# A change to a kernel

A Trainium2 kernel in Tile for eight cores. Each change is traced through the code before it is run; then its result is given, and at the end why.

## The inputs

From the reference program:

~~~python
D_MODEL = 1024
BATCH = 1
SEQ = 2048
DEPTH = 1
CHUNK = 64
Q_BLOCK = 128
MIX_WIDTH = D_MODEL
DIFF_WIDTH = MIX_WIDTH // 2
HGRN_WIDTH = MIX_WIDTH - DIFF_WIDTH
DIFF_HEAD_DIM = 64
DIFF_HEADS = DIFF_WIDTH // (2 * DIFF_HEAD_DIM)
HGRN_EXPAND = 128
HGRN_HEADS = HGRN_WIDTH // HGRN_EXPAND
HGRN_DK = HGRN_EXPAND
HGRN_DV = HGRN_WIDTH // HGRN_HEADS
D_FF = ((8 * D_MODEL + 3 * 256 - 1) // (3 * 256)) * 256
NORM_EPS = 1e-6
IN_WIDTHS = (
    2 * DIFF_HEADS * DIFF_HEAD_DIM,
    2 * DIFF_HEADS * DIFF_HEAD_DIM,
    DIFF_HEADS * 2 * DIFF_HEAD_DIM,
    HGRN_HEADS * HGRN_DK,
    HGRN_HEADS * HGRN_DK,
    HGRN_HEADS * HGRN_DV,
    HGRN_HEADS * HGRN_DV,
)
D_IN = sum(IN_WIDTHS)
SPLIT_POINTS = tuple(int(v) for v in np.cumsum(IN_WIDTHS)[:-1])
kernel_name = "hymba_diffattn_hgrn2_trunk"
_drawn_inputs = setup_float32
def setup_float32(seed: int = 0) -> dict:
    key = jax.random.key(0)
    ks = jax.random.split(key, 17)
    def normal(k, shape, scale):
        return jax.random.normal(k, shape, jnp.float32) * scale
    return {
        "x": normal(ks[0], (BATCH, SEQ, D_MODEL), 1.0),
        "attn_norm_g": 1.0 + normal(ks[1], (DEPTH, D_MODEL), 0.02),
        "w_in": normal(ks[2], (DEPTH, D_MODEL, D_IN), D_MODEL ** -0.5),
        "q_norm_g": 1.0 + normal(ks[3], (DEPTH, DIFF_HEAD_DIM), 0.02),
        "k_norm_g": 1.0 + normal(ks[4], (DEPTH, DIFF_HEAD_DIM), 0.02),
        "lambda_q1": normal(ks[5], (DEPTH, DIFF_HEAD_DIM), 0.1),
        "lambda_k1": normal(ks[6], (DEPTH, DIFF_HEAD_DIM), 0.1),
        "lambda_q2": normal(ks[7], (DEPTH, DIFF_HEAD_DIM), 0.1),
        "lambda_k2": normal(ks[8], (DEPTH, DIFF_HEAD_DIM), 0.1),
        "subln_g": 1.0 + normal(ks[9], (DEPTH, 2 * DIFF_HEAD_DIM), 0.02),
        "lower_bounds": normal(ks[10], (DEPTH, HGRN_HEADS * HGRN_DK), 0.1),
        "hgrn_norm_g": 1.0 + normal(ks[11], (DEPTH, HGRN_DV), 0.02),
        "w_out": normal(ks[12], (DEPTH, MIX_WIDTH, D_MODEL), MIX_WIDTH ** -0.5),
        "ffn_norm_g": 1.0 + normal(ks[13], (DEPTH, D_MODEL), 0.02),
        "w_gate": normal(ks[14], (DEPTH, D_MODEL, D_FF), D_MODEL ** -0.5),
        "w_up": normal(ks[15], (DEPTH, D_MODEL, D_FF), D_MODEL ** -0.5),
        "w_down": normal(ks[16], (DEPTH, D_FF, D_MODEL), D_FF ** -0.5),
    }
def setup_float32(seed=0):
    import zlib
    import numpy as np
    out = dict(_drawn_inputs(seed))
    spreads = {}
    factors = {'q_norm_g': 4.432,
     'k_norm_g': 5.52,
     'lambda_q1': 8.0,
     'lambda_k2': 2.952,
     'subln_g': 4.934,
     'hgrn_norm_g': 6.869,
     'ffn_norm_g': 4.325}
    for name, (base, spread) in spreads.items():
        noise = np.random.default_rng([zlib.crc32(name.encode()), seed]).standard_normal(out[name].shape)
        drawn = base * np.exp(spread * noise) if base else spread * noise
        out[name] = __import__('jax').numpy.asarray(drawn.astype(out[name].dtype))
    for name, factor in factors.items():
        out[name] = (out[name] * factor).astype(out[name].dtype)
    return out
def setup_inputs():
    return {k: jnp.asarray(v).astype(jnp.bfloat16) for k, v in setup_float32(0).items()}
~~~

## The kernel

This version passes the check below. Parts that the changes do not touch are left out, as marked.

~~~python
import math
import numpy as np
import ml_dtypes
from concourse import mybir
import concourse.bass as bass
AF = mybir.ActivationFunctionType
ALU = mybir.AluOpType
AX = mybir.AxisListType
BF = mybir.dt.bfloat16
F16 = mybir.dt.float16
F32 = mybir.dt.float32
U16 = mybir.dt.uint16
EPS = 1e-6
BIG = 30000.0
GROUPS = [list(range(8))]
def input_shard_spec():
    return {"x": (None, ("core_a", "core_b", "hbm"), None)}
def _tables():
    s = np.arange(128)[:, None]
    t = np.arange(128)[None, :]
    def level(m):
        return (s // (2 * m) == t // (2 * m)) & (s % (2 * m) < m) & (t % (2 * m) >= m)
# ... lines 23 to 49 left out
def kernel(tc, ins, outs):
    nc = tc.nc
    out = outs[0]
    T = {k: nc.inline_tensor(v, name="tab_" + k) for k, v in _tables().items()}
    W_WO, W_WG, W_R1, W_T, W_R3, W_M = 0, 16384, 61440, 106496, 118784, 163840
    A_X, A_HT = W_M, W_M + 4096
    A_KA, A_QA, A_VA = W_M + 8192, W_M + 16384, W_M + 20480
    A_Z = W_M + 24640 + 32
    A_Z = (A_Z + 31) // 32 * 32
    A_MIX = A_HT
    with (
        tc.tile_pool(name="const", bufs=1) as cp,
        tc.tile_pool(name="small", bufs=4) as sp,
        tc.tile_pool(name="map", bufs=1) as mp,
        tc.tile_pool(name="ps", bufs=1, space=bass.MemoryType.PSUM) as pp,
    ):
        def ring(tag, bufs):
            return lambda shape, dt=F32: pp.tile(shape, dt, name=tag, tag=tag, bufs=bufs)
        s1_, s2_, po_, mm, hg_ = ring("s1", 2), ring("s2", 2), ring("po", 2), ring("mm", 1), ring("hg", 1)
        turn = [0]
        def st(shape, dt=F32):
            turn[0] += 1
            return (s1_ if turn[0] % 2 else s2_)(shape, dt)
        def dep(inst, on):
            tc.add_manual_dep(inst.ins, on.ins.name, mybir.DependencyInfo(mybir.DependencyClass.Sync, mybir.DependencyReason.DATA),
                              reason="queue order")
        def behind(inst, on):
            tc.add_manual_dep(inst.ins, on.ins.name, mybir.DependencyInfo(mybir.DependencyClass.NoSync, mybir.DependencyReason.DATA),
                              reason="issue order")
        def at(shape, dt, off, name):
            return mp.tile(shape, dt, name=name, offset=off)
        chain = []
        def wload(dst, src, after=None):
            d = nc.sync.dma_start(out=dst, in_=src)
            if len(chain) >= 3:
                dep(d, chain[-3])
            if after is not None:
                dep(d, after)
            chain.append(d)
        onesb = cp.tile([128, 128], BF, name="onesb")
        nc.vector.memset(onesb[:], 1.0)
        zb = cp.tile([128, 512], BF, name="zb")
        nc.vector.memset(zb[:], 0.0)
        wp = st([128, 512])
        for _ in range(12):
# ... lines 95 to 98 left out
        nc.sync.dma_start(out=xt[:, 1], in_=xd[:, 1])
        nc.scalar.preload_act_table_set("natural_log_exp_and_others")
        def cload(name, shape, dt, src, eng=None):
            t = cp.tile(shape, dt, name=name)
            (eng or nc.gpsimd).dma_start(out=t[:], in_=src)
            return t
        idh = cload("idh", [128, 128], F16, T["idh"][:], nc.scalar)
        ag = cload("ag", [128, 8], BF, ins["attn_norm_g"][0].rearrange("(k p) -> p k", p=128), nc.scalar)
        wid = ins["w_in"][0].rearrange("(k p) e -> p k e", p=128)
        NQ, NK, NV, NQR, NF, NI, NG = range(7)
        slot = {}
        order = [NK, NQ, NV, NQR, NG, NF, NI]
        for i, n in enumerate(order):
            w = at([128, 8, 512], BF, W_R1 + i * 8192, f"win{n}")
            for hf in range(2):
                wload(w[:, hf * 4:hf * 4 + 4], wid[:, hf * 4:hf * 4 + 4, n * 512:(n + 1) * 512])
            slot[n] = w
        KA = at([128, 2, 2048], F16, A_KA, "KA")
        QA = at([128, 2, 1024], F16, A_QA, "QA")
        pk = cload("pk", [128, 1024], U16, T["pk"][:], nc.scalar)
        blk, idb, nidh, m0 = (pk[:, i * 128:(i + 1) * 128].bitcast(d) for i, d in enumerate([BF, BF, F16, BF]))
        mk = pk[:, 512:1024].rearrange("p (l n) -> p l n", l=4)
        qg = cp.tile([128, 1], BF, name="qg")
        kg = cp.tile([128, 1], BF, name="kg")
        for g, n in ((kg, "k_norm_g"), (qg, "q_norm_g")):
            for j in range(2):
                nc.gpsimd.dma_start(out=g[j * 64:j * 64 + 64, :], in_=ins[n][0].rearrange("(p o) -> p o", o=1))
        lamv = cp.tile([128, 4, 64], BF, name="lamv")
        for i, n in enumerate(["lambda_q1", "lambda_q2", "lambda_k1", "lambda_k2"]):
# ... lines 128 to 130 left out
        fg = cload("fg", [128, 8], BF, ins["ffn_norm_g"][0].rearrange("(k p) -> p k", p=128))
        pid = nc.gpsimd.partition_id()
        wt = cp.tile([128, 72], F32, name="wt")
        nc.gpsimd.dma_start(out=wt[:], in_=T["wt"][bass.ds(pid, 1), :].to_broadcast([128, 72]))
        VA = at([128, 16, 130], BF, A_VA, "VA")
        eps64 = cp.tile([128, 1], F32, name="eps64")
        nc.vector.memset(eps64[:], 64 * EPS)
        eps = cp.tile([128, 1], F32, name="eps")
        nc.vector.memset(eps[:], EPS)
        scm = cp.tile([128, 4, 256], BF, name="scm")
        nc.gpsimd.memset(scm[:], 1.0)
        nc.gpsimd.memset(scm[:, :, 0:1], 0.0)
        agf = cp.tile([128, 8], F32, name="agf")
        nc.scalar.copy(agf[:], ag[:])
        hT = at([128, 8, 256], F16, A_HT, "hT")
        for t in range(2):
            junk = at([128, 1024], BF, W_R3 + t * 2048, f"junk{t}")
            xn = at([128, 1024], F16, W_R3 + 4096 + t * 2048, f"xn{t}")
            ss = sp.tile([128, 1], F32, name="ss")
            nc.scalar.activation(junk[:], xt[:, t], AF.Square, accum_out=ss[:])
            ln = sp.tile([128, 1], F32, name="ln")
            nc.scalar.activation(ln[:], ss[:], AF.Ln, scale=1.0 / 1024, bias=eps[:])
            rs = sp.tile([128, 1], F32, name="rs")
# ... lines 154 to 163 left out
        kgf = cp.tile([128, 1], F32, name="kgf")
        qgf = cp.tile([128, 1], F32, name="qgf")
# ... lines 166 to 171 left out
        nc.gpsimd.dma_start(out=QA[64:81], in_=T["qa"][:])
        def projT(n, half):
            if n == NK:
                return kps[half]
            ps = st([128, 2, 256])
            for m in range(2):
                c = (half * 2 + m) * 128
                for k in range(8):
                    nc.tensor.matmul(ps[:, m], slot[n][:, k, c:c + 128], hT[:, k], start=(k == 0), stop=(k == 7))
            return ps
        def projN(n, t):
            ps = st([128, 512])
            for k in range(8):
                nc.tensor.matmul(ps[:], hT[:, k, t * 128:(t + 1) * 128], slot[n][:, k], start=(k == 0), stop=(k == 7))
            return ps
# ... lines 187 to 197 left out
        nc.gpsimd.memset(vsrc[:, :, :, 128:130], 1.0)
        def qknorm(n, half, gvec):
            ps = projT(n, half)
            o = W_R3 + 8192 + ((half + (0 if n == NK else 2)) % 2) * 6144
# ... lines 202 to 213 left out
        for half in range(2):
# ... lines 215 to 219 left out
        for half in range(2):
# ... lines 221 to 223 left out
        with tc.issue_after(qlast.ins):
            lp = sp.tile([128, 2, 64], F32, name="lp", bufs=1)
            nc.vector.tensor_mul(lp[:], lamv[:, 0:2], lamv[:, 2:4])
            ls = sp.tile([128, 2], F32, name="ls")
            nc.vector.reduce_sum(ls[:], lp[:], axis=AX.X)
            le = sp.tile([128, 2], F32, name="le")
            lexp = nc.scalar.activation(le[:], ls[:], AF.Exp)
            nlam = cp.tile([128, 1], F32, name="nlam")
            lam_init = 0.8 - 0.6 * math.exp(-0.3 * 0)
            nc.vector.scalar_tensor_tensor(nlam[:], le[:, 1:2], -lam_init, le[:, 0:1], op0=ALU.add, op1=ALU.subtract)
            sgf = cp.tile([128, 1], F32, name="sgf")
            nc.vector.tensor_scalar(sgf[:], sg[:], 1.0 - lam_init, None, op0=ALU.mult)
            hgf = cp.tile([128, 1], F32, name="hgf")
            nc.vector.tensor_copy(hgf[:], hg[:])
        for t in range(2):
            ps = projN(NV, t)
            vv = vsrc[:].rearrange("p (h r) j n -> p h r j n", r=2)
            nc.vector.tensor_copy(vv[:, :, 0, t, 0:128], ps[:].rearrange("p (h n) -> p h n", h=4))
            nc.vector.tensor_copy(vv[:, :, 1, t, 0:128], vv[:, :, 0, t, 0:128])
        with tc.collective(replica_groups=GROUPS, shared_outs=[KA[0:64], QA[0:64], VA[:]], sems=3) as cc:
            ki = qi = 0
            for j in range(2):
                ki += cc.remote_dma_broadcast_einops(KA[0:64, j].rearrange("p (r n) -> p r n", r=8), ksrc[j * 64:j * 64 + 64],
                                                     remote_sem=cc.sems[0], rearrange="R p S n -> S p R n")
            for j in range(2):
                qi += cc.remote_dma_broadcast_einops(QA[0:64, j].rearrange("p (r n) -> p r n", r=8), qsrc[j * 64:j * 64 + 64],
                                                     remote_sem=cc.sems[1], rearrange="R p S n -> S p R n")
            vi = cc.remote_dma_broadcast_einops(VA[:].rearrange("p (r j) n -> p r (j n)", r=8), vsrc[:].rearrange("p s j n -> p s (j n)"),
                                                remote_sem=cc.sems[2], rearrange="R p S n -> S p R n")
            vsend = cc.last_trigger
            cc.wait_inc(cc.sems[0], ki, acquire=[KA[0:64]])
            cc.wait_inc(cc.sems[1], qi, acquire=[QA[0:64]])
            cc.wait_inc(cc.sems[2], vi, acquire=[VA[:]])
        wo = at([128, 8, 1024], BF, W_WO, "wo")
        wod = ins["w_out"][0].rearrange("(k p) e -> p k e", p=128)
        for k in range(0, 8, 2):
            wload(wo[:, k:k + 2], wod[:, k:k + 2], after=vsend if k == 0 else None)
        wg = at([128, 8, 2816], BF, W_WG, "wg")
        wgd = ins["w_gate"][0].rearrange("(k p) e -> p k e", p=128)
        for k in range(8):
            for hf in range(2):
                wload(wg[:, k, hf * 1408:(hf + 1) * 1408], wgd[:, k, hf * 1408:(hf + 1) * 1408])
        ET = mybir.EngineType
        order_guard = tc.manual_schedule(engines={ET.PE, ET.Activation, ET.DVE, ET.Pool})
        order_guard.__enter__()
        R = W_R3
        mixT = at([128, 8, 256], BF, A_MIX, "mixT")
        bc = at([128, 4, 256], F32, R, "bc")
        kh = at([128, 4, 256], BF, R + 20480, "kh")
        qh = at([128, 4, 256], BF, R + 22528, "qh")
        gT = at([128, 4, 256], BF, R + 24576, "gT")
        vh = at([128, 2, 512], BF, R + 26624, "vh")
        fa = at([128, 4, 256], F32, R + 28672, "fa")
        fb = at([128, 4, 256], F32, R + 32768, "fb")
        def fl(t):
            return t[:].rearrange("p a b -> p (a b)")
        for n, dst in ((NQR, qh), (NG, gT)):
            for half in range(2):
                ps = projT(n, half)
                nc.scalar.activation(dst[:, half * 2:half * 2 + 2], ps[:], AF.Silu)
        nc.scalar.preload_act_table_set("natural_log_exp_and_others")
        odT = at([128, 8, 128], BF, W_T + 8192, "odT")
        corder = [7, 6, 5, 4, 3, 2, 1, 0]
        s1q = [(c, pi, j) for c in corder for pi in range((c + 2) // 2) for j in range(2)]
        s2q = [(c, k0, j) for c in corder for k0 in range(0, 2 * c + 2, 4) for j in range(2)]
        T_ = dict(u=0, np=0)
        later, qa_tick, mpts, pos = {}, {}, {}, {}
        LEAD = 13
        def defer(n, fn):
            later.setdefault(T_["u"] + n, []).append(fn)
        def qcol(c):
            return slice(c * 128, (c + 1) * 128)
        def step1():
            c, pi, j = s1q.pop(0)
            n = 256 * (c + 1)
            parts = (n + 511) // 512
            k0 = pi * 512
            kn = min(512, n - k0)
            if (pi, j) == (0, 0):
                mpts[c] = sp.tile([128, 2, 4], F32, name="mpt")
            S = s1_([128, 512])
            nc.tensor.matmul(S[:, 0:kn], QA[:, j, qcol(c)], KA[:, j, k0:k0 + kn], start=True, stop=True)
            nc.vector.reduce_max(mpts[c][:, j, pi:pi + 1], S[:, 0:kn], axis=AX.X)
            if (pi, j) == (parts - 1, 1):
                mh = sp.tile([128, 2], F16, name="mh")
                nc.vector.reduce_max(mh[:], mpts[c][:, :, 0:parts], axis=AX.X)
                def fin():
                    pm = mm([128, 2, 128])
                    for jj in range(2):
                        nc.tensor.matmul(pm[64:65, jj], mh[:, jj:jj + 1], nidh, start=True, stop=True)
                    nc.scalar.copy(QA[64:65, :, qcol(c)], pm[64:65])
                    qa_tick[c] = T_["u"]
                defer(1, fin)
        def step2():
            c, k0, j = s2q.pop(0)
            nk = 2 * (c + 1)
            kn = min(4, nk - k0)
            S = s2_([128, 4, 128])
            P = at([128, 4, 128], BF, W_T + (T_["np"] % 8) * 1024, f"P{c}{j}{k0}")
            T_["np"] += 1
            for k in range(kn):
                kb = k0 + k
                nc.tensor.matmul(S[:, k], KA[:, j, kb * 128:(kb + 1) * 128], QA[:, j, qcol(c)], start=True, stop=True)
            nc.scalar.activation(P[:, 0:kn], S[:, 0:kn], AF.Exp)
            def pv():
                if (k0, j) == (0, 0):
                    pos[c] = po_([128, 2, 256])
                po = pos[c]
                for k in range(kn):
                    kb = k0 + k
                    nc.tensor.matmul(po[:, j, 0:130], P[:, k], VA[:, kb], start=(kb == 0 and j == 0), stop=(kb == nk - 1 and j == 1))
                if k0 + kn == nk and j == 1:
                    finish(c, po)
            defer(2, pv)
        def finish(c, po):
            r = sp.tile([128, 2], F32, name="r")
            c1 = sp.tile([128, 1], F32, name="c1")
            o0 = sp.tile([128, 128], F32, name="o0", bufs=2)
            od = sp.tile([128, 128], F32, name="od", bufs=2)
            jk = sp.tile([128, 128], BF, name="jk", bufs=2)
            ss = sp.tile([128, 1], F32, name="ss2")
            ln = sp.tile([128, 1], F32, name="ln2")
            rs = sp.tile([128, 1], F32, name="rs2")
            on = sp.tile([128, 128], BF, name="on", bufs=2)
            pts = []
            def a():
                nc.vector.reciprocal(r[:], po[:, :, 128])
                nc.vector.tensor_mul(c1[:], r[:, 1:2], nlam[:])
                nc.scalar.mul(o0[:], po[:, 0, 0:128], r[:, 0:1])
            def b():
                nc.vector.scalar_tensor_tensor(od[:], po[:, 1, 0:128], c1[:], o0[:], op0=ALU.mult, op1=ALU.add)
            def d():
                nc.scalar.activation(jk[:], od[:], AF.Square, accum_out=ss[:])
                nc.scalar.activation(ln[:], ss[:], AF.Ln, scale=1.0 / 128, bias=eps[:])
                nc.scalar.activation(rs[:], ln[:], AF.Exp, scale=-0.5)
            def e():
                nc.vector.tensor_scalar(on[:], od[:], rs[:], None, op0=ALU.mult)
            def f():
                pt = mm([128, 128], BF)
                pts.append(pt)
                nc.tensor.transpose(pt[:], on[:], idb)
            def g():
                nc.vector.tensor_scalar(odT[:, c], pts[0][:], sgf[:], None, op0=ALU.mult)
            for n, fn in enumerate((a, b, d, e, f, g)):
                defer(n + 1, fn)
        def attn_busy():
            return bool(s1q or s2q or any(t > T_["u"] for t in later))
        def tick(fill=None, two=True):
            T_["u"] += 1
            for fn in later.pop(T_["u"], []):
                fn()
            if s1q and len(s2q) - len(s1q) < LEAD:
                step1()
            if two and s2q and s2q[0][0] in qa_tick and qa_tick[s2q[0][0]] + 2 <= T_["u"]:
                step2()
            if fill is not None:
                next(fill, None)
        def projs():
            for half in range(2):
                ps = po_([128, 2, 256])
                for m in range(2):
                    c = (half * 2 + m) * 128
                    for k in range(8):
                        nc.tensor.matmul(ps[:, m], slot[NF][:, k, c:c + 128], hT[:, k], start=(k == 0), stop=(k == 7))
                        if (m * 8 + k) % 6 == 5:
                            yield
                nc.vector.tensor_scalar_max(fa[:, half * 2:half * 2 + 2], ps[:], -16.0)
                yield
            nc.scalar.activation(fb[:], fa[:], AF.Exp, scale=-1.0)
            nc.scalar.activation(fb[:], fb[:], AF.Ln, bias=1.0)
            for t in range(2):
                ps = po_([128, 512])
                for k in range(8):
                    nc.tensor.matmul(ps[:], hT[:, k, t * 128:(t + 1) * 128], slot[NI][:, k], start=(k == 0), stop=(k == 7))
                    if k % 3 == 2:
                        yield
                nc.scalar.copy(vh[:, t], ps[:])
                if t == 0:
                    nc.vector.tensor_tensor_scan(fl(bc), fl(scm), fl(fb), 0.0, op0=ALU.mult, op1=ALU.add)
                    nc.gpsimd.tensor_add(fa[:], fa[:], fb[:])
                yield
        KL = [at([128, 1024], BF, R + 4096 + i * 4096, f"KL{i}") for i in range(2)]
        QL = [at([128, 1024], BF, R + 6144 + i * 4096, f"QL{i}") for i in range(2)]
        qb = at([128, 4, 256], BF, R + 18432, "qb")
        Eb = at([128, 4, 256], BF, R + 12288, "Eb")
        sc0 = at([128, 4, 256], BF, R + 14336, "sc0")
        sc1 = at([128, 4, 128], BF, R + 16384, "sc1")
        S_in = at([128, 4, 128], BF, R + 17408, "S_in")
        sct = [sc0[:, :, 0:128], sc1[:]]
        LV = [4, 128, 8, 64, 32, 16]
        lev = {}
        def lv_geom(i):
            m = LV[i]
            nb = 1024 // (2 * m) if m > 4 else 128
            return m, nb, 1024 // nb, fl(bc).rearrange("p (n w) -> p n w", n=nb)
        def lv_diff(i):
            m, nb, w, b3 = lv_geom(i)
            D = at([128, nb, w], F32, R + 28672 + (i % 2) * 4096, f"D{i}")
            if m > 4:
                lo, up = slice(0, m), slice(m, 2 * m)
                rf = b3[:, :, m - 1:m].to_broadcast([128, nb, m])
                nc.gpsimd.tensor_sub(D[:, :, lo], b3[:, :, lo], rf)
                nc.gpsimd.tensor_sub(D[:, :, up], rf, b3[:, :, up])
            else:
                nc.gpsimd.tensor_sub(D[:], b3, b3[:, :, 3:4].to_broadcast([128, nb, w]))
            lev[i] = [D]
        def lv_exp(i):
            m, nb, w, b3 = lv_geom(i)
            E = at([128, nb, w], BF, R + 36864 + (i % 2) * 4096, f"E{i}")
            nc.scalar.activation(E[:], lev[i][0][:], AF.Exp)
            lev[i].append(E)
            if m == 4:
                E2 = at([128, nb, w], BF, R + 36864 + 2048 + (i % 2) * 4096, f"F{i}")
                nc.scalar.activation(E2[:], lev[i][0][:], AF.Exp, scale=-1.0)
                lev[i].append(E2)
        def lv_mul(i):
            m, nb, w, b3 = lv_geom(i)
            kv, qv, kh3, qh3 = (x.rearrange("p (n w) -> p n w", n=nb) for x in (KL[i % 2][:], QL[i % 2][:], fl(kh), fl(qh)))
            lo, up = (slice(0, m), slice(m, 2 * m)) if m > 4 else (slice(0, 8), slice(0, 8))
            E, E2 = lev[i][1], lev[i][-1]
            nc.vector.tensor_mul(kv[:, :, lo], kh3[:, :, lo], E[:, :, lo])
            nc.vector.tensor_mul(qv[:, :, up], qh3[:, :, up], E2[:, :, up])
        def lv_mm(i, t):
            m = LV[i]
            K4, Q4 = (x[:].rearrange("p (h n) -> p h n", h=4) for x in (KL[i % 2], QL[i % 2]))
            if m == 128:
                if t == 0:
                    ps = hg_([128, 4, 128])
                    for h in range(4):
                        nc.tensor.matmul(ps[:, h], K4[:, h, 0:128], Q4[:, h, 128:256], start=True, stop=True)
                    nc.scalar.copy(sc0[:, :, 128:256], ps[:])
                return
            ps = hg_([128, 4, 128])
            if m <= 8:
                for h in range(4):
                    nc.tensor.matmul(ps[:, h], K4[:, h, t * 128:(t + 1) * 128], Q4[:, h, t * 128:(t + 1) * 128], start=True, stop=True)
                nc.vector.copy_predicated(sct[t], mk[:, 3 if m == 4 else 2].unsqueeze(1).to_broadcast([128, 4, 128]), ps[:])
                return
            for b0 in range(0, 128, 2 * m):
                for h in range(4):
                    o = t * 128 + b0
                    nc.tensor.matmul(ps[b0:b0 + m, h, 0:m], K4[:, h, o:o + m], Q4[:, h, o + m:o + 2 * m], start=True, stop=True)
            for b0 in range(0, 128, 2 * m):
                nc.scalar.copy(sct[t][b0:b0 + m, :, b0 + m:b0 + 2 * m], ps[b0:b0 + m, :, 0:m])
        UG = at([128, 8, 520], U16, A_Z, "UG")
        us = at([128, 520], U16, R + 10240, "us")
        def hgrn():
            Dl = at([128, 4, 256], F32, R + 32768, "Dl")
            nc.vector.tensor_sub(Dl[:], bc[:], bc[:, :, 255:256].to_broadcast([128, 4, 256]))
            nc.scalar.activation(kh[:], fa[:], AF.Exp, scale=-1.0)
            for i in range(2):
                nc.gpsimd.memset(sct[i], 0.0)
            lv_diff(0)
            yield
            El = at([128, 4, 256], BF, R + 4096, "El")
            nc.scalar.activation(El[:], Dl[:], AF.Exp)
            yield
            kl = at([128, 4, 256], BF, R + 6144, "kl")
            nc.vector.tensor_mul(kl[:], kh[:], El[:])
            lv_diff(1)
            yield
            pt = hg_([128, 2, 4, 128], BF)
            for t in range(2):
                for h in range(4):
                    nc.tensor.transpose(pt[:, t, h], kl[:, h, t * 128:(t + 1) * 128], idb)
            yield
            kt = at([128, 2, 4, 128], BF, R + 8192, "kt")
            nc.vector.tensor_copy(kt[:], pt[:])
            yield
            pu = hg_([128, 4, 128])
            for h in range(4):
                for t in range(2):
                    nc.tensor.matmul(pu[:, h], kt[:, t, h], vh[:, t, h * 128:(h + 1) * 128], start=(t == 0), stop=(t == 1))
            yield
            nc.scalar.copy(us[:, 0:512].bitcast(BF), pu[:].rearrange("p a b -> p (a b)"))
            nc.vector.tensor_copy(us[:, 512:520].bitcast(F32), bc[:, :, 255])
            yield
            with tc.collective(replica_groups=GROUPS, shared_outs=[UG[:]], sems=1) as cc:
                inc = cc.remote_dma_broadcast_einops(UG[:], us[:], remote_sem=cc.sems[0], repeat="R p f -> S p R f")
                lv_exp(0)
                yield
                lv_mul(0)
                lv_diff(2)
                yield
                lv_mm(0, 0)
                lv_exp(1)
                yield
                lv_mm(0, 1)
                lv_mul(1)
                lv_diff(3)
                yield
                lv_exp(2)
                yield
                lv_mm(1, 0)
                cc.wait_inc(cc.sems[0], inc, acquire=[UG[:]])
            yield
            lv_mul(2)
            lv_exp(3)
            lv_diff(4)
            yield
            lv_mm(2, 0)
            pr = sp.tile([128, 4, 8, 8], F32, name="pr", bufs=1)
            Bv = UG[:, :, 512:520].bitcast(F32).rearrange("p i h -> p h i")
            for h in range(4):
                nc.gpsimd.tensor_mul(pr[:, h], Bv[:, h].unsqueeze(1).to_broadcast([128, 8, 8]),
                                     wt[:, 0:64].rearrange("p (j i) -> p j i", j=8))
            yield
            lv_mm(2, 1)
            lv_mul(3)
            lv_diff(5)
            yield
            sm = sp.tile([128, 4, 8], F32, name="sm", bufs=1)
# ... lines 536 to 540 left out
            wj = sp.tile([128, 4, 8], F32, name="wj", bufs=1)
# ... lines 542 to 568 left out
            for hp in range(2):
# ... lines 570 to 577 left out
                yield
                p2 = mm([128, 512])
                nc.tensor.matmul(p2[:], onesb[:], sq[:].rearrange("p a b -> p (a b)"), start=True, stop=True)
                rt = at([128, 2, 256], F32, R + 36864 + 1024 + hp * 4096, f"ort{hp}")
                rtf = rt[:].rearrange("p a b -> p (a b)")
                nc.scalar.activation(rtf, p2[:], AF.Ln, scale=1.0 / 128, bias=eps[:])
                nc.scalar.activation(rtf, rtf, AF.Exp, scale=-0.5)
                nc.gpsimd.tensor_mul(rt[:], rt[:], gT[:, hp * 2:hp * 2 + 2])
                yield
                nc.vector.scalar_tensor_tensor(mixT[:, 4 + hp * 2:6 + hp * 2], po[:], hgf[:], rt[:], op0=ALU.mult, op1=ALU.mult)
                yield
        for _ in projs():
            tick(two=False)
        wu = at([128, 8, 2816], BF, W_R1, "wu")
        wud = ins["w_up"][0].rearrange("(k p) e -> p k e", p=128)
        for k in range(8):
            for hf in range(2):
                wload(wu[:, k, hf * 1408:(hf + 1) * 1408], wud[:, k, hf * 1408:(hf + 1) * 1408])
        hgen = hgrn()
        while attn_busy():
            tick(hgen)
        for _ in hgen:
            pass
        order_guard.__exit__(None, None, None)
        with tc.collective(replica_groups=GROUPS, shared_outs=[mixT[:, 0:4]], sems=1) as cc:
            inc = cc.remote_dma_broadcast_einops(mixT[:, 0:4].rearrange("p h (r n) -> p (h r) n", r=2), odT[:],
                                                 remote_sem=cc.sems[0], rearrange="R p S n -> S p R n")
            cc.wait_inc(cc.sems[0], inc, acquire=[mixT[:, 0:4]])
        wd = at([128, 22, 1024], BF, W_R3, "wd")
        wdd = ins["w_down"][0].rearrange("(k p) e -> p k e", p=128)
        for k in range(0, 22, 2):
            wload(wd[:, k:k + 2], wdd[:, k:k + 2])
        x1 = at([128, 2, 1024], F32, A_Z, "x1")
        h2T = at([128, 2, 8, 128], BF, A_KA + 11264, "h2T")
        S4 = [[st([128, 512]) for hf in range(2)] for t in range(2)]
        def wout(t, ks):
            for hf in range(2):
                for k in ks:
                    nc.tensor.matmul(S4[t][hf][:], mixT[:, k, t * 128:(t + 1) * 128], wo[:, k, hf * 512:(hf + 1) * 512],
                                     start=(k == 4), stop=(k == 3))
        wout(0, range(4, 8))
        wout(1, range(4, 8))
        for t in range(2):
            wout(t, range(4))
            for hf in range(2):
                nc.vector.tensor_add(x1[:, t, hf * 512:(hf + 1) * 512], S4[t][hf][:], xt[:, t, hf * 512:(hf + 1) * 512])
            junk = at([128, 1024], BF, W_T + t * 2048, f"junkf{t}")
            ss = sp.tile([128, 2], F32, name="ssf")
            for hf in range(2):
                hs = slice(hf * 512, (hf + 1) * 512)
                nc.scalar.activation(junk[:, hs], x1[:, t, hs], AF.Square, accum_out=ss[:, hf:hf + 1])
            s2 = sp.tile([128, 1], F32, name="s2f")
            nc.vector.tensor_add(s2[:], ss[:, 0:1], ss[:, 1:2])
            ln = sp.tile([128, 1], F32, name="ln")
            nc.scalar.activation(ln[:], s2[:], AF.Ln, scale=1.0 / 1024, bias=eps[:])
            rs = sp.tile([128, 1], F32, name="rs")
            nc.scalar.activation(rs[:], ln[:], AF.Exp, scale=-0.5)
            xn = at([128, 1024], BF, W_T + 4096 + t * 2048, f"xnf{t}")
            pt = po_([128, 8, 128], BF)
            for hf in range(2):
                hs = slice(hf * 512, (hf + 1) * 512)
                nc.vector.tensor_scalar(xn[:, hs], x1[:, t, hs], rs[:], None, op0=ALU.mult)
                for k in range(hf * 4, hf * 4 + 4):
                    nc.tensor.transpose(pt[:, k], xn[:, k * 128:(k + 1) * 128], idb)
            nc.vector.tensor_mul(h2T[:, t], pt[:], fg[:].unsqueeze(2).to_broadcast([128, 8, 128]))
        outv = out[0].rearrange("(r t p) c -> t p r c", r=8, t=2)
        for t in range(2):
            ff = at([128, 22, 128], BF, A_KA + t * 5632, f"ff{t}")
            for f0 in range(0, 22, 4):
                fn = min(4, 22 - f0)
                pg = st([128, 4, 128])
                pu = st([128, 4, 128])
                for f in range(fn):
                    fc = slice((f0 + f) * 128, (f0 + f + 1) * 128)
                    for k in range(8):
                        nc.tensor.matmul(pg[:, f], wg[:, k, fc], h2T[:, t, k], start=(k == 0), stop=(k == 7))
                for f in range(fn):
                    fc = slice((f0 + f) * 128, (f0 + f + 1) * 128)
# ... lines 656 to 661 left out
            for i, (c0, c1) in enumerate(zip(cuts, cuts[1:])):
                w = c1 - c0
                S = po_([128, 512])
# ... lines 665 to 669 left out
                with tc.collective(replica_groups=GROUPS, shared_outs=[ev[:]], sems=1) as cc:
                    inc = cc.remote_dma_broadcast_einops(ev[:], y[:, 0:w], remote_sem=cc.sems[0], repeat="R p f -> S p R f")
                    cc.wait_inc(cc.sems[0], inc, acquire=[ev[:]])
                nc.sync.dma_start(out=outv[t][:, :, c0:c1], in_=ev[:])
~~~

## The check

Each version is built for the chip and then run in the instruction-level simulator with its race detector on. The run must end, and the outputs must be finite and agree with the reference within bounds. A version can fail by a data race, a semaphore race, a deadlock, NaN or inf, wrong values, a read of memory that it has not written, or a refusal by the build. The simulator fills memory that was never written with NaN and refuses most reads of bytes that still belong to an earlier tile. Tile gives a tile its slot at its first write; tiles of one tag take their slots in the order in which the code first writes them, while other ready work may be reordered; a deadlock over slots is found when the kernel is built. The race detector takes semaphore waits and drains, with what follows from them, as order. Queue order serves between TensorE's matmuls and transposes, except in the row-tile case below; on another engine it does not order a compute instruction's write after an earlier compute instruction's read, whatever the distance. It also counts as data races, when nothing orders them, two engines on one PSUM bank and 32-partition quadrant, reads included; two matmuls from different row tiles of one tiling mode into one bank and quadrant; and two Pool instructions in which different Q7 cores both read or both write the same 16 partitions, the cores being counted from each operand's start partition. A wait on an engine's compute instruction covers its earlier compute instructions. Most reads of SBUF or PSUM bytes last written under another tensor's name are refused, padding included.

## Change 1, to the kernel above

~~~diff
--- before.py
+++ after.py
@@ -107,12 +107,15 @@
         wid = ins["w_in"][0].rearrange("(k p) e -> p k e", p=128)
         NQ, NK, NV, NQR, NF, NI, NG = range(7)
         slot = {}
-        order = [NK, NQ, NV, NQR, NG, NF, NI]
-        for i, n in enumerate(order):
-            w = at([128, 8, 512], BF, W_R1 + i * 8192, f"win{n}")
+        place = {NK: 5, NQ: 6, NV: 0, NF: 1, NQR: 2, NG: 3, NI: 4}
+        order = [NK, NQ, NV, NF, NQR, NG, NI]
+        def win_load(n, after=None):
             for hf in range(2):
-                wload(w[:, hf * 4:hf * 4 + 4], wid[:, hf * 4:hf * 4 + 4, n * 512:(n + 1) * 512])
-            slot[n] = w
+                wload(slot[n][:, hf * 4:hf * 4 + 4], wid[:, hf * 4:hf * 4 + 4, n * 512:(n + 1) * 512], after=after if hf == 0 else None)
+        for n in order:
+            slot[n] = at([128, 8, 512], BF, W_R1 + place[n] * 8192, f"win{n}")
+            if n in (NK, NQ, NV, NF):
+                win_load(n)
         KA = at([128, 2, 2048], F16, A_KA, "KA")
         QA = at([128, 2, 1024], F16, A_QA, "QA")
         pk = cload("pk", [128, 1024], U16, T["pk"][:], nc.scalar)
@@ -245,19 +248,22 @@
             for j in range(2):
                 ki += cc.remote_dma_broadcast_einops(KA[0:64, j].rearrange("p (r n) -> p r n", r=8), ksrc[j * 64:j * 64 + 64],
                                                      remote_sem=cc.sems[0], rearrange="R p S n -> S p R n")
+            win_load(NQR, cc.last_trigger)
             for j in range(2):
                 qi += cc.remote_dma_broadcast_einops(QA[0:64, j].rearrange("p (r n) -> p r n", r=8), qsrc[j * 64:j * 64 + 64],
                                                      remote_sem=cc.sems[1], rearrange="R p S n -> S p R n")
+            win_load(NG, cc.last_trigger)
             vi = cc.remote_dma_broadcast_einops(VA[:].rearrange("p (r j) n -> p r (j n)", r=8), vsrc[:].rearrange("p s j n -> p s (j n)"),
                                                 remote_sem=cc.sems[2], rearrange="R p S n -> S p R n")
             vsend = cc.last_trigger
+            win_load(NI, vsend)
             cc.wait_inc(cc.sems[0], ki, acquire=[KA[0:64]])
             cc.wait_inc(cc.sems[1], qi, acquire=[QA[0:64]])
             cc.wait_inc(cc.sems[2], vi, acquire=[VA[:]])
         wo = at([128, 8, 1024], BF, W_WO, "wo")
         wod = ins["w_out"][0].rearrange("(k p) e -> p k e", p=128)
         for k in range(0, 8, 2):
-            wload(wo[:, k:k + 2], wod[:, k:k + 2], after=vsend if k == 0 else None)
+            wload(wo[:, k:k + 2], wod[:, k:k + 2], after=None)
         wg = at([128, 8, 2816], BF, W_WG, "wg")
         wgd = ins["w_gate"][0].rearrange("(k p) e -> p k e", p=128)
         for k in range(8):
@@ -277,13 +283,10 @@
         fb = at([128, 4, 256], F32, R + 32768, "fb")
         def fl(t):
             return t[:].rearrange("p a b -> p (a b)")
-        for n, dst in ((NQR, qh), (NG, gT)):
-            for half in range(2):
-                ps = projT(n, half)
-                nc.scalar.activation(dst[:, half * 2:half * 2 + 2], ps[:], AF.Silu)
-        nc.scalar.preload_act_table_set("natural_log_exp_and_others")
+        sc0 = at([128, 4, 256], BF, R + 14336, "sc0")
+        sc1 = at([128, 4, 128], BF, R + 16384, "sc1")
         odT = at([128, 8, 128], BF, W_T + 8192, "odT")
-        corder = [7, 6, 5, 4, 3, 2, 1, 0]
+        corder = [7, 0, 6, 1, 5, 2, 4, 3]
         s1q = [(c, pi, j) for c in corder for pi in range((c + 2) // 2) for j in range(2)]
         s2q = [(c, k0, j) for c in corder for k0 in range(0, 2 * c + 2, 4) for j in range(2)]
         T_ = dict(u=0, np=0)
@@ -319,7 +322,7 @@
             nk = 2 * (c + 1)
             kn = min(4, nk - k0)
             S = s2_([128, 4, 128])
-            P = at([128, 4, 128], BF, W_T + (T_["np"] % 8) * 1024, f"P{c}{j}{k0}")
+            P = at([128, 4, 128], BF, W_T + (T_["np"] % 5) * 1024, f"P{c}{j}{k0}")
             T_["np"] += 1
             for k in range(kn):
                 kb = k0 + k
@@ -378,36 +381,53 @@
                 step2()
             if fill is not None:
                 next(fill, None)
-        def projs():
-            for half in range(2):
-                ps = po_([128, 2, 256])
-                for m in range(2):
-                    c = (half * 2 + m) * 128
-                    for k in range(8):
-                        nc.tensor.matmul(ps[:, m], slot[NF][:, k, c:c + 128], hT[:, k], start=(k == 0), stop=(k == 7))
-                        if (m * 8 + k) % 6 == 5:
-                            yield
-                nc.vector.tensor_scalar_max(fa[:, half * 2:half * 2 + 2], ps[:], -16.0)
-                yield
-            nc.scalar.activation(fb[:], fa[:], AF.Exp, scale=-1.0)
-            nc.scalar.activation(fb[:], fb[:], AF.Ln, bias=1.0)
-            for t in range(2):
-                ps = po_([128, 512])
+        def proj_t(n, half, ring):
+            ps = ring([128, 2, 256])
+            for m in range(2):
+                c = (half * 2 + m) * 128
                 for k in range(8):
-                    nc.tensor.matmul(ps[:], hT[:, k, t * 128:(t + 1) * 128], slot[NI][:, k], start=(k == 0), stop=(k == 7))
-                    if k % 3 == 2:
+                    nc.tensor.matmul(ps[:, m], slot[n][:, k, c:c + 128], hT[:, k], start=(k == 0), stop=(k == 7))
+                    if (m * 8 + k) % 6 == 5:
                         yield
-                nc.scalar.copy(vh[:, t], ps[:])
-                if t == 0:
-                    nc.vector.tensor_tensor_scan(fl(bc), fl(scm), fl(fb), 0.0, op0=ALU.mult, op1=ALU.add)
-                    nc.gpsimd.tensor_add(fa[:], fa[:], fb[:])
-                yield
+            return ps
+        def run(gen, step=None):
+            while True:
+                try:
+                    next(gen)
+                except StopIteration as e:
+                    return e.value
+                if step is not None:
+                    step()
+        Dl = at([128, 4, 256], F32, R + 32768, "Dl")
+        El = at([128, 4, 256], BF, A_Z, "El")
+        kl = at([128, 4, 256], BF, W_T + 10240, "kl")
+        kt = at([128, 2, 4, 128], BF, W_T + 5120, "kt")
+        def step_a():
+            tick(two=False)
+        for half in range(2):
+            ps = run(proj_t(NF, half, po_))
+            nc.vector.tensor_scalar_max(fa[:, half * 2:half * 2 + 2], ps[:], -16.0)
+        nc.scalar.activation(fb[:], fa[:], AF.Exp, scale=-1.0)
+        nc.scalar.activation(fb[:], fb[:], AF.Ln, bias=1.0)
+        nc.gpsimd.tensor_add(fa[:], fa[:], fb[:])
+        nc.vector.tensor_tensor_scan(fl(bc), fl(scm), fl(fb), 0.0, op0=ALU.mult, op1=ALU.add)
+        nc.vector.tensor_sub(Dl[:], bc[:], bc[:, :, 255:256].to_broadcast([128, 4, 256]))
+        for i in range(2):
+            nc.gpsimd.memset((sc0[:, :, 0:128], sc1[:])[i], 0.0)
+        pq0 = run(proj_t(NQR, 0, po_))
+        pq1 = run(proj_t(NQR, 1, po_), step_a)
+        nc.scalar.activation(El[:], Dl[:], AF.Exp)
+        nc.scalar.activation(kh[:], fa[:], AF.Exp, scale=-1.0)
+        for half, ps in enumerate((pq0, pq1)):
+            nc.scalar.activation(qh[:, half * 2:half * 2 + 2], ps[:], AF.Silu)
+        for half, ring in enumerate((hg_, mm)):
+            ps = run(proj_t(NG, half, ring), step_a)
+            nc.scalar.activation(gT[:, half * 2:half * 2 + 2], ps[:], AF.Silu)
+        nc.scalar.preload_act_table_set("natural_log_exp_and_others")
         KL = [at([128, 1024], BF, R + 4096 + i * 4096, f"KL{i}") for i in range(2)]
         QL = [at([128, 1024], BF, R + 6144 + i * 4096, f"QL{i}") for i in range(2)]
         qb = at([128, 4, 256], BF, R + 18432, "qb")
         Eb = at([128, 4, 256], BF, R + 12288, "Eb")
-        sc0 = at([128, 4, 256], BF, R + 14336, "sc0")
-        sc1 = at([128, 4, 128], BF, R + 16384, "sc1")
         S_in = at([128, 4, 128], BF, R + 17408, "S_in")
         sct = [sc0[:, :, 0:128], sc1[:]]
         LV = [4, 128, 8, 64, 32, 16]
@@ -466,29 +486,41 @@
             for b0 in range(0, 128, 2 * m):
                 nc.scalar.copy(sct[t][b0:b0 + m, :, b0 + m:b0 + 2 * m], ps[b0:b0 + m, :, 0:m])
         UG = at([128, 8, 520], U16, A_Z, "UG")
-        us = at([128, 520], U16, R + 10240, "us")
+        us = at([128, 520], U16, A_Z + 8352, "us")
+        def proj_i():
+            for t in range(2):
+                ps = po_([128, 512])
+                for k in range(8):
+                    nc.tensor.matmul(ps[:], hT[:, k, t * 128:(t + 1) * 128], slot[NI][:, k], start=(k == 0), stop=(k == 7))
+                    if k % 2 == 1:
+                        yield
+                nc.scalar.copy(vh[:, t], ps[:])
         def hgrn():
-            Dl = at([128, 4, 256], F32, R + 32768, "Dl")
-            nc.vector.tensor_sub(Dl[:], bc[:], bc[:, :, 255:256].to_broadcast([128, 4, 256]))
-            nc.scalar.activation(kh[:], fa[:], AF.Exp, scale=-1.0)
-            for i in range(2):
-                nc.gpsimd.memset(sct[i], 0.0)
             lv_diff(0)
-            yield
-            El = at([128, 4, 256], BF, R + 4096, "El")
-            nc.scalar.activation(El[:], Dl[:], AF.Exp)
-            yield
-            kl = at([128, 4, 256], BF, R + 6144, "kl")
             nc.vector.tensor_mul(kl[:], kh[:], El[:])
+            yield
             lv_diff(1)
-            yield
+            lv_exp(0)
+            yield
+            lv_mul(0)
+            yield
+            lv_mm(0, 0)
+            lv_exp(1)
+            yield
+            lv_mm(0, 1)
+            lv_diff(2)
+            yield
+            lv_mul(1)
             pt = hg_([128, 2, 4, 128], BF)
             for t in range(2):
                 for h in range(4):
                     nc.tensor.transpose(pt[:, t, h], kl[:, h, t * 128:(t + 1) * 128], idb)
             yield
-            kt = at([128, 2, 4, 128], BF, R + 8192, "kt")
             nc.vector.tensor_copy(kt[:], pt[:])
+            lv_diff(3)
+            yield
+            lv_mm(1, 0)
+            yield
             yield
             pu = hg_([128, 4, 128])
             for h in range(4):
@@ -500,28 +532,16 @@
             yield
             with tc.collective(replica_groups=GROUPS, shared_outs=[UG[:]], sems=1) as cc:
                 inc = cc.remote_dma_broadcast_einops(UG[:], us[:], remote_sem=cc.sems[0], repeat="R p f -> S p R f")
-                lv_exp(0)
-                yield
-                lv_mul(0)
-                lv_diff(2)
-                yield
-                lv_mm(0, 0)
-                lv_exp(1)
-                yield
-                lv_mm(0, 1)
-                lv_mul(1)
-                lv_diff(3)
                 yield
                 lv_exp(2)
                 yield
-                lv_mm(1, 0)
+                lv_mul(2)
+                lv_exp(3)
+                lv_diff(4)
+                yield
+                lv_mm(2, 0)
+                yield
                 cc.wait_inc(cc.sems[0], inc, acquire=[UG[:]])
-            yield
-            lv_mul(2)
-            lv_exp(3)
-            lv_diff(4)
-            yield
-            lv_mm(2, 0)
             pr = sp.tile([128, 4, 8, 8], F32, name="pr", bufs=1)
             Bv = UG[:, :, 512:520].bitcast(F32).rearrange("p i h -> p h i")
             for h in range(4):
@@ -586,39 +606,47 @@
                 yield
                 nc.vector.scalar_tensor_tensor(mixT[:, 4 + hp * 2:6 + hp * 2], po[:], hgf[:], rt[:], op0=ALU.mult, op1=ALU.mult)
                 yield
-        for _ in projs():
-            tick(two=False)
         wu = at([128, 8, 2816], BF, W_R1, "wu")
         wud = ins["w_up"][0].rearrange("(k p) e -> p k e", p=128)
         for k in range(8):
             for hf in range(2):
                 wload(wu[:, k, hf * 1408:(hf + 1) * 1408], wud[:, k, hf * 1408:(hf + 1) * 1408])
         hgen = hgrn()
+        def step_b():
+            tick(hgen)
+        run(proj_i(), step_b)
         while attn_busy():
             tick(hgen)
-        for _ in hgen:
-            pass
-        order_guard.__exit__(None, None, None)
+        wd = at([128, 22, 1024], BF, W_R3, "wd")
+        wdd = ins["w_down"][0].rearrange("(k p) e -> p k e", p=128)
         with tc.collective(replica_groups=GROUPS, shared_outs=[mixT[:, 0:4]], sems=1) as cc:
             inc = cc.remote_dma_broadcast_einops(mixT[:, 0:4].rearrange("p h (r n) -> p (h r) n", r=2), odT[:],
                                                  remote_sem=cc.sems[0], rearrange="R p S n -> S p R n")
+            odsend = cc.last_trigger
+            for _ in hgen:
+                pass
+            S4 = [[(s1_, s2_)[hf]([128, 512]) for hf in range(2)] for t in range(2)]
+            def wout(t, ks):
+                for hf in range(2):
+                    for k in ks:
+                        nc.tensor.matmul(S4[t][hf][:], mixT[:, k, t * 128:(t + 1) * 128], wo[:, k, hf * 512:(hf + 1) * 512],
+                                         start=(k == 4), stop=(k == 3))
+            wout(0, range(4, 8))
+            wout(1, range(4, 8))
+            warm = hg_([128, 512])
+            for _ in range(6):
+                nc.tensor.matmul(warm[:], onesb[:], zb[:], start=True, stop=True)
             cc.wait_inc(cc.sems[0], inc, acquire=[mixT[:, 0:4]])
-        wd = at([128, 22, 1024], BF, W_R3, "wd")
-        wdd = ins["w_down"][0].rearrange("(k p) e -> p k e", p=128)
         for k in range(0, 22, 2):
-            wload(wd[:, k:k + 2], wdd[:, k:k + 2])
+            wload(wd[:, k:k + 2], wdd[:, k:k + 2], after=odsend if k == 0 else None)
         x1 = at([128, 2, 1024], F32, A_Z, "x1")
         h2T = at([128, 2, 8, 128], BF, A_KA + 11264, "h2T")
-        S4 = [[st([128, 512]) for hf in range(2)] for t in range(2)]
-        def wout(t, ks):
-            for hf in range(2):
-                for k in ks:
-                    nc.tensor.matmul(S4[t][hf][:], mixT[:, k, t * 128:(t + 1) * 128], wo[:, k, hf * 512:(hf + 1) * 512],
-                                     start=(k == 4), stop=(k == 3))
-        wout(0, range(4, 8))
-        wout(1, range(4, 8))
+        wout(0, range(4))
+        wout(1, range(4))
+        warm = hg_([128, 512])
+        for _ in range(8):
+            nc.tensor.matmul(warm[:], onesb[:], zb[:], start=True, stop=True)
         for t in range(2):
-            wout(t, range(4))
             for hf in range(2):
                 nc.vector.tensor_add(x1[:, t, hf * 512:(hf + 1) * 512], S4[t][hf][:], xt[:, t, hf * 512:(hf + 1) * 512])
             junk = at([128, 1024], BF, W_T + t * 2048, f"junkf{t}")
@@ -639,7 +667,10 @@
                 nc.vector.tensor_scalar(xn[:, hs], x1[:, t, hs], rs[:], None, op0=ALU.mult)
                 for k in range(hf * 4, hf * 4 + 4):
                     nc.tensor.transpose(pt[:, k], xn[:, k * 128:(k + 1) * 128], idb)
-            nc.vector.tensor_mul(h2T[:, t], pt[:], fg[:].unsqueeze(2).to_broadcast([128, 8, 128]))
+                nc.vector.tensor_mul(h2T[:, t, hf * 4:hf * 4 + 4], pt[:, hf * 4:hf * 4 + 4],
+                                     fg[:, hf * 4:hf * 4 + 4].unsqueeze(2).to_broadcast([128, 4, 128]))
+            if t == 1:
+                order_guard.__exit__(None, None, None)
         outv = out[0].rearrange("(r t p) c -> t p r c", r=8, t=2)
         for t in range(2):
             ff = at([128, 22, 128], BF, A_KA + t * 5632, f"ff{t}")
~~~

### Trace

1. Hunks in order.
- Weight loads: `place`/`order` move the seven `win` slots. NQR, NG and NI load later, inside the first collective.
- `wo` loses `after=vsend`.
- The NQR/NG projections move, and `sc0`/`sc1` are declared earlier.
- `corder` becomes `[7, 0, 6, 1, 5, 2, 4, 3]`.
- `P` rotates over 5 places instead of 8.
- `projs` is split into direct code with `step_a`, plus `proj_i` with `step_b`. `Dl`, `El`, `kl`, `kt` and `us` get new offsets.
- `hgrn` is reordered around its collective.
- The tail keeps the manual schedule open over the mixT collective and `wout`. `S4` takes s1/s2 slots, `warm` takes hg, and `wd` waits on `odsend`.
- The `h2T` multiply is halved.

2. Map places. `W_T` = 106496. Five P tiles fill +0..5120, `kt` +5120..7168, `odT` +8192..10240, `kl` +10240..12288, which is where `W_R3` starts. The `win` places end at 61440 + 57344 = 118784. NK sits at 102400..110592 and NQ at 110592..118784. Both were consumed by the qknorm projections before P, `kt` or `kl` is written. `wu` ends at 106496 and waits for the other slots' readers. No overlap of live data appears here.

3. `A_Z` = 188512. `UG` takes 8320 bytes, to 196832. `us` at +8352 takes 1040, to 197904. The printed const tiles come to about 7000 bytes and the small ones to about 6700, giving near 211600 against about 212,800. Some const and small tiles may lie in left-out lines, so the sum cannot be finished; the printed part fits. `El` shares `A_Z` with `UG`, but `kl` reads `El` in the first `hgrn` step, and `UG` is opened later.

4. Is `vh` written before `pu` reads it? `proj_i` yields 4 times per `t`, so `step_b` runs 8 ticks. Next number 8 of `hgrn` ends after `lv_mm(1, 0)`, number 9 is the bare yield, and number 10 is `pu`. `nc.scalar.copy(vh[:, t], ps[:])` for t=1 comes after the eighth tick and before the ninth. That read is covered.

5. Tick numbers. `proj_t` yields when `(m * 8 + k) % 6 == 5`, at indices 5 and 11: 2 ticks. `step_a` runs for pq1 and the two NG halves, so ticks 1 to 6 have `two=False`. From tick 7, `step_b` allows step2. s1q holds per c, in `corder`: 8, 2, 8, 2, 6, 4, 6, 4 entries, cumulative 8, 10, 18, 20, 26, 30, 36, 40. s2q has the same counts.

One step1 runs per tick while step1s minus step2s is below 13. c=7 completes at tick 8 and its `fin` runs at tick 9, so `qa_tick[7]` = 9 and step2 starts at tick 11. From there both run each tick and the lead stays at 10. Step2 number i falls on tick 10+i.

The guard `qa_tick + 2` holds for each c: c=6 needs 21 and starts at 21, c=1 needs 23 and starts at 29, c=5 needs 29 and starts at 31, c=2 needs 33 and starts at 37.

6. The po ring (2 slots). ps_t1 of `proj_i` is written from tick 10's end to tick 14. pos[7] opens at tick 13, in the slot of ps_t0, which the `vh` copy has freed. pos[0] opens at tick 21, after ps_t1's copy. pos[6] opens at tick 23; `finish(7)` was called at tick 20, so its last po read, `b`, is at tick 22. pos[5] opens at 33, and `b` of c=6 is at 32. The printed po users find a slot in program order.

7. The mm ring has `bufs` 1. Two attention users: `fin` (`pm = mm([128, 2, 128])`, read by `nc.scalar.copy` in the same callback) and `f` (`pt = mm([128, 128], BF)`, read by `g` one tick later). Does a `fin` ever come between an `f` and its `g`?

`fin` ticks are cumulative + 1: 9, 11, 19, 21, 27, 31, 37, 41. `finish` is called at 10 + cumulative + 2: 20, 22, 30, 32, 38, 42, 48, 52. `enumerate` gives `f` a delay of 5: 25, 27, 35, 37, 43, 47, 53, 57. Ticks 27 (f of c=0, fin of c=5) and 37 (f of c=1, fin of c=4) coincide.

8. Tick 27 by hand. `f` was appended at tick 22 and `fin` at tick 26, so `f` runs first.
- PE order: transpose into pt, later `fin`'s matmul into pm, then step1's matmul into S.
- s1q is not empty (26 done, lead 10), so `step1()` issues it and `nc.vector.reduce_max(mpts[c][:, j, pi:pi + 1], ...)` on VectorE.
- Tick 28: `g`, `nc.vector.tensor_scalar(odT[:, c], pts[0][:], ...)`, on VectorE.

pm needs the only mm slot, freed when `g` has read pt. `g` stands behind tick 27's `reduce_max` on VectorE. That reduction needs S from the matmul that stands behind pm's matmul on TensorE. This is a cycle.

9. Could reordering break it? `manual_schedule(engines={ET.PE, ET.Activation, ET.DVE, ET.Pool})` is open here and names both engines, so code order holds on each. The Trainium skill's page on TensorE says matmuls start and complete in program order, with only weight loads pulled ahead, and its page on PSUM has the VectorE queue strictly FIFO. S cannot pass pm, nor `g` pass the reduction.

10. Does the older order test this count? There step2 number i fell on tick 12+i. The `fin` ticks were 9, 17, 23, 29, 33, 37, 39, 41 and the `f` ticks 27, 35, 41, 47 and on. Tick 41 coincided as well, but all 40 step1s were done by tick 40, so no `reduce_max` stood before `g`. The fill at that tick lies partly in left-out `hgrn` lines. The new `corder` puts a coincidence while s1q still holds 14 entries, and that is the difference.

11. Remaining places.
- `wout(1, range(4, 8))`: `S4` takes two s1 and two s2 slots after attention has drained, so slots exist.
- The first `warm` is unread, harmless on hg.
- `wd` is first written only after the R readers.
- mixT overlays `hT`, whose last reader is `proj_i`, before any mixT write.
- The halved `h2T` multiply reads pt columns already transposed; on the first half the second half's transposes follow into the same bank, and Tile orders a same-bank pair of engines within one tile.
- `_tables` and the left-out `hgrn` lines are not needed for the finding.

12. Weighing: the tick 27 cycle depends only on printed counts and holds on every schedule that keeps the manual order. The space sum is a lesser doubt. The forecast is a deadlock over the mm slot, found at build.

Verdict before the run: it deadlocks (chance of passing: 6 in 100).

### Result

The version deadlocked.

~~~text
concourse.bass_interp.DeadlockException: Deadlock detected!
Tile mm_1063 (needed by I-1064, InstMatmult from kernel.py::316) is waiting for a slot of tag 'mm' (without tag= or offset=, a tile's tag is its name) of pool 'ps' (bufs=1); all of that tag's slots are held by mm_1057.
If the tiles on a line above must be live at the same time, raise bufs= for their tag or give some of them another tag.
Core 0, ins I-1065, InstMatmult from kernel.py::316 deadlocked waiting for instruction I-1064, InstMatmult from kernel.py::316 to start in instruction I-1065
Core 0, ins I-1066, InstTensorCopy from kernel.py::317 deadlocked waiting for instruction I-1064, InstMatmult from kernel.py::316 to complete in instruction I-1066
Core 0, ins I-1066, InstTensorCopy from kernel.py::317 deadlocked waiting for instruction I-1065, InstMatmult from kernel.py::316 to complete in instruction I-1066
Core 0, ins I-1069, InstMatmult from kernel.py::308 deadlocked waiting for instruction I-1065, InstMatmult from kernel.py::316 to start in instruction I-1069
Core 0, ins I-1070, InstTensorReduce from kernel.py::309 deadlocked waiting for instruction I-1069, InstMatmult from kernel.py::308 to complete in instruction I-1070
Core 0, ins I-1073, InstMatmult from kernel.py::329 deadlocked waiting for instruction I-1069, InstMatmult from kernel.py::308 to start in instruction I-1073
Core 0, ins I-1074, InstMatmult from kernel.py::329 deadlocked waiting for instruction I-1073, InstMatmult from kernel.py::329 to start in instruction I-1074
Core 0, ins I-1075, InstActivation from kernel.py::330 deadlocked waiting for instruction I-1074, InstMatmult from kernel.py::329 to complete in instruction I-1075
Core 0, ins I-1075, InstActivation from kernel.py::330 deadlocked waiting for instruction I-1073, InstMatmult from kernel.py::329 to complete in instruction I-1075
Core 0, ins I-1075, InstActivation from kernel.py::330 deadlocked waiting for instruction I-1066
~~~

## Trying a fix

Steps 7 and 8 found it: mm_1063 is `fin`'s `pm` at tick 27 (line 316), and the holder mm_1057 is `f`'s `pt`. I-1069 and I-1070 are step1's matmul and `reduce_max`. `g` must be issued directly behind its transpose; the ring tags already take all eight banks.

~~~diff
--- before.py
+++ after.py
@@ -349,5 +349,4 @@
             rs = sp.tile([128, 1], F32, name="rs2")
             on = sp.tile([128, 128], BF, name="on", bufs=2)
-            pts = []
             def a():
                 nc.vector.reciprocal(r[:], po[:, :, 128])
@@ -364,9 +363,7 @@
             def f():
                 pt = mm([128, 128], BF)
-                pts.append(pt)
                 nc.tensor.transpose(pt[:], on[:], idb)
-            def g():
-                nc.vector.tensor_scalar(odT[:, c], pts[0][:], sgf[:], None, op0=ALU.mult)
-            for n, fn in enumerate((a, b, d, e, f, g)):
+                nc.vector.tensor_scalar(odT[:, c], pt[:], sgf[:], None, op0=ALU.mult)
+            for n, fn in enumerate((a, b, d, e, f)):
                 defer(n + 1, fn)
         def attn_busy():
~~~

The read of `pt` now precedes tick 27's `reduce_max` on VectorE and needs only the transpose, so `pm` gets its slot; tick 37 is cured alike. Attention drains at tick 57 instead of 58. The risks are left-out `hgrn` users of mm, hg or po, whose ticks the change moved, and the space, whose sum step 3 left unfinished. Passing is more likely than not. Chance of passing: 70 in 100.

The patched version passed the check.

The run confirms that issuing the read of `pt` in `f` ends the deadlock, and that the left-out lines and the space hold for the check; the patched version was not run on a chip. The patch cures the fault. It gives up the tick between transpose and read, so tick 27's `reduce_max` now queues behind a VectorE wait for the transpose. "`g` must be issued directly behind its transpose" is too strong: putting `fin` off at those two ticks until `g` has been issued would break the cycle too.

## Why change 1 failed

The deciding rule has two parts. The message gives `mm` one slot, and `manual_schedule` in the code holds each engine to code order, so the read that frees the slot has to stand ahead of any VectorE work that waits for the slot's next user.

In the passing kernel `f` and `fin` also meet, at tick 41, but `s1q` is empty by then, so no `reduce_max` from `step1` stood before `g`.

On a chip. The build stops while the instructions are being ordered, so no program exists and nothing reaches a chip.

The trace in hindsight. The forecast was right; step 7 decided it by finding the coincidence at tick 27, and step 8 laid out the cycle. One detail of step 1 is false: `Dl` gets no new offset, since it stays at `R + 32768` and only its declaration moves; the forecast does not rest on it. The second coincidence, tick 37, was not reached by the failing run. Step 10's account of the older tick 41 leaves the fill at that tick to left-out `hgrn` lines. Step 3's unfinished space sum is settled: the patched version keeps these offsets and passes.

To carry over. When a change reorders work that shares a tag's slots under a fixed engine order, tabulate when every user of the tag takes its slot and when its last reader is issued. Where a user asks for a slot while all are held, check whether the release it needs is queued behind work that waits for that user.
